# A change to a kernel

A Trainium2 kernel in Tile. Each change is traced through the code before it is run; then its result is given, and at the end why.

## The inputs

From the reference program:

~~~python
D_MODEL = 2048
BATCH = 1
SEQ = 512
DEPTH = 2
N_MIXERS = 2
GRID_W = 64
N_META = 16
NORM_EPS = 1e-6
ATTN_HEADS = 16
ATTN_KV_HEADS = 8
ATTN_GROUP = ATTN_HEADS // ATTN_KV_HEADS
ATTN_HEAD_DIM = 128
ATTN_WIDTH = ATTN_HEADS * ATTN_HEAD_DIM
ATTN_KV_WIDTH = ATTN_KV_HEADS * ATTN_HEAD_DIM
ATTN_IN = 2 * ATTN_WIDTH + 2 * ATTN_KV_WIDTH
Q_BLOCK = 128
ROPE_THETA = 10000.0
ROPE_AXIS_DIM = ATTN_HEAD_DIM // 2
GLA_HEADS = 4
GLA_KEY_DIM = D_MODEL // 2
GLA_VALUE_DIM = D_MODEL
GLA_HEAD_K = GLA_KEY_DIM // GLA_HEADS
GLA_HEAD_V = GLA_VALUE_DIM // GLA_HEADS
GLA_GATE_RANK = 16
GLA_GATE_NORMALIZER = 16.0
GLA_CHUNK = 64
GLA_IN = 2 * GLA_KEY_DIM + 2 * GLA_VALUE_DIM + 2 * GLA_GATE_RANK
N_ATTN_LAYERS = (DEPTH + 1) // 2
N_GLA_LAYERS = DEPTH // 2
kernel_name = "hybrid_attn_gla_interleaved_encoder"
_drawn_inputs = setup_inputs
def setup_inputs(seed: int = 0) -> dict:
    key = jax.random.key(seed)
    ks = jax.random.split(key, 13)
    f32 = jnp.float32
    nrm = lambda k, shape, scale: jax.random.normal(k, shape, f32) * scale
    return {
        "x": nrm(ks[0], (BATCH, SEQ, D_MODEL), 1.0),
        "meta_tokens": nrm(ks[1], (N_META, D_MODEL), 1.0),
        "pre_norm": 1.0 + nrm(ks[2], (DEPTH, D_MODEL), 0.02),
        "post_norm": 1.0 + nrm(ks[3], (DEPTH, D_MODEL), 0.02),
        "attn_w_in": nrm(ks[4], (N_ATTN_LAYERS, D_MODEL, ATTN_IN), D_MODEL ** -0.5),
        "attn_q_norm": 1.0 + nrm(ks[5], (N_ATTN_LAYERS, ATTN_HEAD_DIM), 0.02),
        "attn_k_norm": 1.0 + nrm(ks[6], (N_ATTN_LAYERS, ATTN_HEAD_DIM), 0.02),
        "attn_w_out": nrm(ks[7], (N_ATTN_LAYERS, ATTN_WIDTH, D_MODEL), ATTN_WIDTH ** -0.5),
        "gla_w_in": nrm(ks[8], (N_GLA_LAYERS, D_MODEL, GLA_IN), D_MODEL ** -0.5),
        "gla_gk_up": nrm(ks[9], (N_GLA_LAYERS, 2, GLA_GATE_RANK, GLA_KEY_DIM), GLA_GATE_RANK ** -0.5),
        "gla_gk_bias": nrm(ks[10], (N_GLA_LAYERS, 2, GLA_KEY_DIM), 0.1),
        "gla_o_norm": 1.0 + nrm(ks[11], (N_GLA_LAYERS, GLA_HEAD_V), 0.02),
        "gla_w_out": nrm(ks[12], (N_GLA_LAYERS, GLA_VALUE_DIM, D_MODEL), GLA_VALUE_DIM ** -0.5),
    }
def setup_inputs(seed=0):
    import zlib
    import numpy as np
    out = dict(_drawn_inputs(seed))
    spreads = {}
    factors = {'attn_k_norm': 2.782, 'gla_o_norm': 4.811}
    for name, (base, spread) in spreads.items():
        noise = np.random.default_rng([zlib.crc32(name.encode()), seed]).standard_normal(out[name].shape)
        drawn = base * np.exp(spread * noise) if base else spread * noise
        out[name] = __import__('jax').numpy.asarray(drawn.astype(out[name].dtype))
    for name, factor in factors.items():
        out[name] = (out[name] * factor).astype(out[name].dtype)
    return out
~~~

## The kernel

This version passes the check below. Parts that the changes do not touch are left out, as marked.

~~~python
import heapq
from itertools import chain
from contextlib import ExitStack
import concourse.bass as bass
import concourse.tile as tile
from concourse import bass_utils, mybir
from concourse.masks import make_identity
from concourse._compat import with_exitstack
F32 = mybir.dt.float32
F32R = mybir.dt.float32r
I32 = mybir.dt.int32
AF = mybir.ActivationFunctionType
ALU = mybir.AluOpType
AX = mybir.AxisListType
PSUM = bass.MemoryType.PSUM
DRAM = bass.MemoryType.DRAM
P = 128
D = 2048
KT = D // P
SEQ = 512
META = 16
T = SEQ + META
HALF = T // 2
EPS = 1e-6
HALVES = ((0, HALF), (HALF, T))
REAL = ((0, SEQ),)
HEADS = 16
KV = 8
G_HEADS = 4
SCALE = 128 ** -0.5
AHEAD = 400
SLOTS = (2.8, 3.5, 3.5, 3.5, 3.5, 3.5, 3.5, 2.6)
class Clock:
    def __init__(self):
        self.t, self.n, self.heap = 0.0, 0, []
    def after(self, dt, fn):
        self.n += 1
        heapq.heappush(self.heap, (self.t + dt, self.n, fn))
    def pop(self):
        t, _, fn = heapq.heappop(self.heap)
        self.t = max(self.t, t)
        fn()
    def step(self, cost):
        end = self.t + cost
        while self.heap and self.heap[0][0] <= end:
            self.pop()
        self.t = max(self.t, end)
    def drive(self, gen):
        h = {"done": False}
        def go():
            try:
                dt = next(gen)
            except StopIteration:
                h["done"] = True
                return
            self.after(dt, go)
        self.after(0.0, go)
        return h
    def finish(self, *hs):
        while not all(h["done"] for h in hs):
            self.pop()
    def flush(self):
        while self.heap:
            self.pop()
# ... lines 65 to 70 left out
):
    nc = tc.nc
    V, A, G, PE = nc.vector, nc.scalar, nc.gpsimd, nc.tensor
    clk = Clock()
    def pool(stack, name, bufs=1, **kw):
        return stack.enter_context(tc.tile_pool(name=name, bufs=bufs, reuse_waits="tile", **kw))
    const = pool(ctx, "const")
    scratch = pool(ctx, "scratch", space=DRAM)
    upool = pool(ctx, "upool")
    wpool = pool(ctx, "wpool", 3)
    ps_p = pool(ctx, "ps_p", 3, space=PSUM)
    h0_d = scratch.tile([KT, P, T], F32, name="h0_d")
    og_d = scratch.tile([KT, P, T], F32, name="og_d")
    h1_d = scratch.tile([4, P, D], F32, name="h1_d")
    with tc.high_priority():
        A.preload_act_table_set("natural_log_exp_and_others")
    ident = const.tile([P, P], F32, name="ident")
    make_identity(nc, ident)
    ones = const.tile([P, P], F32, name="ones")
    V.memset(ones, 1.0)
    ones_r = const.tile([P, P], F32R, name="ones_r")
    V.tensor_copy(ones_r, ones)
    rows = const.tile([P, P], F32, name="rows")
    rows0 = const.tile([KT, P], F32, name="rows0")
    G.memset(rows, 0.0)
    cols = const.tile([P, P], F32, name="cols")
    nc.sync.dma_start(out=rows0, in_=pre_norm[0].rearrange("(r p) -> r p", p=P))
    def col(i):
        return cols[:, i:i + 1]
    PRE, POST, BIAS, ONORM, QN, KN = 0, 32, 64, 80, 84, 85
    uh = upool.tile([P, KT, T], F32R, name="uh")
    ul = upool.tile([P, KT, T], F32R, name="ul")
    def split(hi, lo, src):
        A.copy(hi, src)
        V.tensor_tensor(lo, src, hi.bitcast(F32), op=ALU.subtract)
    def rsqrt_inplace(t):
        A.activation(t, t, AF.Ln)
        A.activation(t, t, AF.Exp, scale=-0.5)
    def sigmoid(o, g):
        A.activation(o, g, AF.Exp, scale=-1.0)
        A.activation(o, o, AF.Ln, bias=1.0)
        A.activation(o, o, AF.Exp, scale=-1.0)
    def weights(src, ahead=AHEAD, queue=nc.sync):
        n = src.shape[-1]
        with tc.high_priority(ahead):
            raw = wpool.tile([P, 1024], F32, tag="wraw", name="wraw", bufs=2)
            hi = wpool.tile([P, 1024], F32R, tag="whi", name="whi")
            lo = wpool.tile([P, 1024], F32R, tag="wlo", name="wlo")
            queue.dma_start(out=raw.rearrange("p (k n) -> p k n", n=n), in_=src)
            split(hi, lo, raw)
        return hi.rearrange("p (k n) -> p k n", n=n), lo.rearrange("p (k n) -> p k n", n=n)
    def three(ps, wh, wl, k, a, b, first, last):
        PE.matmul(ps, wh, uh[:, k, a:b], start=first, stop=False)
        PE.matmul(ps, wh, ul[:, k, a:b], start=False, stop=False)
        PE.matmul(ps, wl, uh[:, k, a:b], start=False, stop=last)
    def project(src, c0, parts, evac, last_k=None):
        ws = [weights(src[:, k0:k0 + 8, c0:c0 + P]) for k0 in (0, 8)]
        for a, b in parts:
            ps = ps_p.tile([P, 512], F32, tag="pp", name="pp")[:, :b - a]
            for k in range(KT):
                wh, wl = ws[k // 8]
                three(ps, wh[:, k % 8], wl[:, k % 8], k, a, b, k == 0, k == KT - 1)
                clk.step(3 * (b - a + 7) / 2400)
                if last_k and (a, b) == parts[-1]:
                    last_k(k)
            evac(ps, a, b)
    def group(srcs, accs, extra, ahead=AHEAD, halves=0, units=None):
        units = units or {}
        order = [(k, p) for p in (0, 1) for k in range(halves)] + [(k, None) for k in range(halves, KT)]
        for k, part in order:
            for i, (src, c0, n) in enumerate(srcs):
                nk = 1024 // n
                if k % nk == 0 and (i, k // nk) not in units:
                    units[i, k // nk] = weights(src[:, k:k + nk, c0:c0 + n], ahead)
            extra(k, part)
            for ps, i, off, a, b in accs:
                if part is not None and (a, b) != HALVES[part]:
                    continue
                wh, wl = units[i, k // (1024 // srcs[i][2])]
                kk = k % (1024 // srcs[i][2])
                three(ps, wh[:, kk, off:off + P], wl[:, kk, off:off + P], k, a, b, k == 0, k == KT - 1)
                clk.step(3 * (b - a + 7) / 2400)
    w_in0 = attn_w_in[0].rearrange("(k p) n -> p k n", p=P)
    w_out0 = attn_w_out[0].rearrange("(k p) n -> p k n", p=P)
    w_in1 = gla_w_in[0].rearrange("(k p) n -> p k n", p=P)
    w_out1 = gla_w_out[0].rearrange("(k p) n -> p k n", p=P)
    TOK = [(t, t * P, P if t < 4 else META) for t in range(5)]
    l0 = ExitStack()
    ps0 = ExitStack()
    c0 = pool(l0, "c0")
    cos = c0.tile([P, T], F32, name="cos")
    sin = c0.tile([P, T], F32, name="sin")
    rrow = c0.tile([P, T], F32, name="rrow")
    erow = c0.tile([P, T], F32, name="erow")
    rcol = c0.tile([P, 5], F32, name="rcol")
    wk = pool(l0, "wk0", 2)
    def take(wcol):
        qw = wk.tile([P, T], F32, tag="qw", name="qw")
        sq = wk.tile([P, T], F32, tag="sq", name="sq", bufs=1)
        def evac(ps, a, b):
            A.activation(qw[:, a:b], ps, AF.Copy, scale=wcol)
            A.activation(sq[:, a:b], ps, AF.Square)
        return qw, sq, evac
    def rope(qw, sq, outs, ps_t):
        qs = wk.tile([P, T], F32, tag="qs", name="qs", bufs=1)
# ... lines 176 to 178 left out
        sh = wk.tile([P, T], F32R, tag="sh", name="sh", bufs=1)
        sl = wk.tile([P, T], F32R, tag="sl", name="sl", bufs=1)
        split(sh, sl, sq)
        f = sq
        G.tensor_tensor(qw, qw, cos, op=ALU.mult)
        G.tensor_tensor(qs, qs, sin, op=ALU.mult)
        def late():
            for a, b in HALVES:
                ps = ps_t.tile([P, 512], F32, tag="t", name="ssq")[:, :b - a]
                PE.matmul(ps, ones_r, sh[:, a:b], start=True, stop=False)
                PE.matmul(ps, ones_r, sl[:, a:b], start=False, stop=True)
                V.scalar_tensor_tensor(f[:, a:b], ps, 1.0 / P, erow[:, a:b], op0=ALU.mult, op1=ALU.add)
            rsqrt_inplace(f)
            V.tensor_tensor(qw, qw, qs, op=ALU.add)
            V.tensor_tensor(qw, qw, f, op=ALU.mult)
            for hi, lo, a, b in outs:
                split(hi, lo, qw[:, a:b])
        clk.after(3.7, late)
    def qk_tiles():
        kh = wk.tile([P, T], F32R, tag="kh", name="kh")
        kl = wk.tile([P, T], F32R, tag="kl", name="kl")
        qh = wk.tile([P, 2 * T], F32R, tag="qh", name="qh")
        ql = wk.tile([P, 2 * T], F32R, tag="ql", name="ql")
        outs = ([(kh, kl, 0, T)], [(qh[:, :T], ql[:, :T], 0, T)],
                [(qh[:, Q1:], ql[:, Q1:], 0, SEQ), (qh[:, T:Q1], ql[:, T:Q1], SEQ, T)])
        return (qh, ql, kh, kl), outs
# ... lines 205 to 208 left out
    ps_g = pool(st, "ps_g", space=PSUM)
    ps_t = pool(st, "ps_t", 2, space=PSUM)
    xt = sp.tile([P, 4, D], F32, name="xt")
    xm = sp.tile([META, D], F32, name="xm")
    xs = [xt[:, t] for t in range(4)] + [xm]
    x_v = x[0].rearrange("(t p) d -> p t d", p=P)
    def load_x(c, n):
        nc.sync.dma_start(out=xt[:, :, c:c + n], in_=x_v[:, :, c:c + n])
# ... lines 217 to 219 left out
    for i, (si, off) in enumerate(((0, 0), (1, 0), (1, P))):
        for j, (a, b) in enumerate(HALVES):
            n = 2 * i + j
            if n < 3:
                ps = ps_p.tile([P, 512], F32, tag="pp", name="pp")
            else:
                ps = ps_g.tile([P, 512], F32, name=f"g{n}")
# ... lines 227 to 229 left out
    with tc.high_priority():
        ct = accs[-1][0]
        PE.transpose(ct[:, :KT], rows0, ident[:KT, :KT])
        pre0 = sp.tile([P, KT], F32, name="pre0")
# ... lines 234 to 236 left out
    for src, r0, n in vec:
        flat = src.rearrange("a b c -> (a b c)") if len(src.shape) == 3 else src.rearrange("a b -> (a b)")
        nc.gpsimd.dma_start(out=rows[r0:r0 + n, :], in_=flat.rearrange("(r p) -> r p", p=P))
    def meta():
        mt = ps_t.tile([P, 512], F32, tag="t", name="mt")[:, :KT * META].rearrange("p (k m) -> p k m", m=META)
        for k in range(KT):
            PE.transpose(mt[:, k], xm[:, k * P:(k + 1) * P], ident[:META, :META])
        h0m = sp.tile([P, KT, META], F32, name="h0m")
        V.tensor_copy(h0m, mt)
        nc.gpsimd.dma_start(out=h0_d[:, :, SEQ:].rearrange("k p m -> p k m"), in_=h0m)
        um = sp.tile([P, KT, META], F32, name="um")
        V.tensor_tensor(um, h0m, pre0.unsqueeze(2).broadcast_to([P, KT, META]), op=ALU.mult)
        split(uh[:, :, SEQ:], ul[:, :, SEQ:], um)
    ss = sp.tile([P, 5], F32, name="ss")
    ssq = sp.tile([P, 5, 4], F32, name="ssq")
    V.memset(ssq, 1.0)
    def start_k(k):
        pt = ps_t.tile([P, 512], F32, tag="t", name="pt")
# ... lines 255 to 259 left out
        h0 = s2.tile([P, SEQ], F32, tag="h0", name="h0", bufs=6)
# ... lines 261 to 266 left out
    def square(q, t):
        n, c = TOK[t][2], q * 512
        junk = s2.tile([P, 512], F32, tag="h0", name="junk", bufs=6)
        V.scalar_tensor_tensor(junk[:n], xs[t][:, c:c + 512], 1.0, xs[t][:, c:c + 512],
                               op0=ALU.mult, op1=ALU.mult, accum_out=ssq[:n, t, q:q + 1])
    accs.sort(key=lambda acc: acc[3])
    def start(k, _):
        for at, c, n in ((0, 256, 256), (0, 512, 512), (2, 1024, 512), (5, 1536, 512)):
            if at == k:
                load_x(c, n)
                if c == 256:
                    nc.sync.dma_start(out=xm, in_=meta_tokens)
        if k == 0:
            start_k(0)
            clk.after(0.9, meta)
        if k + 1 < KT:
            start_k(k + 1)
    group([(w_in0, 2048, P), (w_in0, 0, 256)], accs, start, 0, units=unit0)
    ct = ps_t.tile([P, 512], F32, tag="t", name="ct")
    PE.transpose(ct[:, :P], rows, ident)
    V.tensor_copy(cols, ct[:, :P])
    first, first_outs = qk_tiles()
    def taken(i):
        qw, sq, evac = take(col(QN if i else KN))
        for j, ps, a, b in banks:
            if j == i:
                evac(ps, a, b)
        return qw, sq
    head0 = taken(0)
    V.reduce_sum(ss, ssq, axis=AX.X)
# ... lines 297 to 299 left out
    for t, c, n in TOK:
        dg = s2.tile([P, P], F32, tag="dg", name="dg")
        V.tensor_scalar(dg, ident, ss[:, t:t + 1], None, op0=ALU.mult)
        mrow = ps_t.tile([P, 512], F32, tag="t", name="mrow")[:, :n]
        PE.matmul(mrow, ones, dg[:, :n], start=True, stop=True)
        V.tensor_copy(rrow[:, c:c + n], mrow)
    V.tensor_scalar(erow, rrow, EPS, None, op0=ALU.mult)
# ... lines 307 to 316 left out
    ps_t = pool(ps0, "ps_t0", 2, space=PSUM)
    ps_o = pool(ps0, "ps_o", space=PSUM)
    NP = 3
    REP = 80
    pn_bufs = [pb.tile([P, T + REP], F32, name=f"pn{i}") for i in range(NP)]
    for t in pn_bufs:
        G.memset(t, 0.0)
    vm_bufs = [pb.tile([REP, P], F32R, name=f"vm{i}") for i in range(2)]
# ... lines 325 to 327 left out
    def values(g):
        vh = wa.tile([P, 4, P], F32R, tag="vh", name="vh")
        vl = wa.tile([P, 4, P], F32R, tag="vl", name="vl")
        vm = vm_bufs[g % 2]
        vt = wa.tile([P, T], F32, tag="vt", name="vt", bufs=1)
        project(w_in0, 3072 + g * P, HALVES, lambda ps, a, b: A.copy(vt[:, a:b], ps))
        def late():
            ps = ps_t.tile([P, 512], F32, tag="t", name="vps")
# ... lines 336 to 342 left out
            pm = ps_t.tile([P, 512], F32, tag="t", name="vpm")[:META, :P]
# ... lines 344 to 351 left out
    def qkv(g):
        qk, outs = qk_tiles()
        for i, c in enumerate((2048 + g * P, 2 * g * P, (2 * g + 1) * P)):
            qw, sq, evac = take(col(KN if i == 0 else QN))
            project(w_in0, c, HALVES, evac)
            rope(qw, sq, outs[i], ps_t)
        return qk, values(g)
    def gate(h, last_k=None):
        gr = wa.tile([P, T], F32, tag="gr", name="gr", bufs=1)
        project(w_in0, 4096 + h * P, HALVES,
                lambda ps, a, b: V.tensor_tensor(gr[:, a:b], ps, rrow[:, a:b], op=ALU.mult), last_k)
        gs = wa.tile([P, T], F32, tag="gs", name="gs", bufs=2)
        sigmoid(gs, gr)
        G.tensor_tensor(gs, gs, gr, op=ALU.mult)
        return gs
    def softmax(n, qh, ql, kh, kl):
        s = ps_s.tile([P, 2, 512], F32, tag="s", name="s")[:n, :, :HALF]
# ... lines 369 to 372 left out
        mx = wa.tile([P, 1], F32, tag="mx", name="mx")[:n]
        sm = wa.tile([P, 1], F32, tag="sm", name="sm")[:n]
        V.reduce_max(mx, s, axis=AX.XY)
# ... lines 376 to 384 left out
    def transposed(pn, n, puts):
        pt = ps_t.tile([P, 512], F32, tag="t", name="pT").rearrange("p (t q) -> p t q", t=4)
        for t in range(4):
            PE.transpose(pt[:, t, :n], pn[:, t * P:(t + 1) * P], ident[:n, :n])
        pm = ps_t.tile([P, 512], F32, tag="t", name="pTm")[:REP]
        PE.transpose(pm[:, :n], pn[:, T:], ident[:n, :n])
        for (ph, pl, pmt), qc, c, m in puts:
            A.copy(ph[:, :, c:c + m], pt[:, :, qc:qc + m])
            V.tensor_tensor(pl[:, :, c:c + m], pt[:, :, qc:qc + m], ph[:, :, c:c + m].bitcast(F32), op=ALU.subtract)
            A.copy(pmt[:, c:c + m], pm[:, qc:qc + m])
            V.tensor_tensor(pmt[64:, c:c + m], pm[64:, qc:qc + m], pmt[64:, c:c + m].bitcast(F32), op=ALU.subtract)
    def p_tiles():
        ph = wa.tile([P, 4, 272], F32R, tag="ph", name="ph")
        pl = wa.tile([P, 4, 272], F32R, tag="pl", name="pl")
        pmt = wa.tile([REP, 272], F32R, tag="pmt", name="pmt")
        return ph, pl, pmt
    def weighted(pts, c, n, vv, o_sb):
        ph, pl, pmt = pts
        vh, vl, vm = vv
        o = ps_o.tile([P, 512], F32, tag="o", name="o")[:, :n]
        for t in range(4):
            PE.matmul(o, vh[:, t, :], ph[:, t, :n], start=(t == 0), stop=False)
            PE.matmul(o, vh[:, t, :], pl[:, t, :n], start=False, stop=False)
            PE.matmul(o, vl[:, t, :], ph[:, t, :n], start=False, stop=False)
        PE.matmul(o, vm, pmt[:, :n], start=False, stop=True)
        A.copy(o_sb[:, c:c + n], o)
# ... lines 411 to 440 left out
    def o_tiles():
        return [wa.tile([P, T], F32, tag="o", name="o_sb", bufs=4) for _ in range(2)]
# ... lines 443 to 446 left out
        att = clk.drive(attention(qk, vv, o_sb, SLOTS[g]))
# ... lines 448 to 459 left out
    last_gs = [gate(14)]
    slots = [wk.tile([P, T], F32, tag=tag, name="ogr", **kw) for tag, kw in
             (("qw", {}), ("qw", {}), ("qs", dict(bufs=1)), ("sq", dict(bufs=1)))]
    slots.append(wa.tile([P, T], F32, tag="vt", name="ogr", bufs=1))
    NS = len(slots)
    def load_og(k):
        if k < 14:
            nc.sync.dma_start(out=slots[k % NS], in_=og_d[k])
    def reload(k):
        if k < 14:
            og = slots[k % NS]
        else:
            if k == 14:
                clk.finish(att)
            og = o_sb[k - 14]
            V.tensor_tensor(og, og, last_gs[k - 14], op=ALU.mult)
        split(uh[:, k], ul[:, k], og)
        load_og(k + NS)
    for k in range(NS):
        load_og(k)
    EARLY = 4
    last_gs.append(gate(15, lambda k: reload(k - 10) if 10 <= k < 10 + EARLY else None))
    accs0, banks0 = [], []
    for m in range(2):
        for j, (a, b) in enumerate(HALVES):
            ps = (ps_t.tile([P, 512], F32, tag="t", name="po") if m and j else
                  ps_p.tile([P, 512], F32, tag="pp", name="pp"))[:, :b - a]
            accs0.append((ps, 0, m * P, a, b))
            banks0.append((m, ps, a, b))
    group([(w_out0, 0, 256)], accs0, lambda k, _: reload(k) if k >= EARLY else None)
    l0.close()
    c1 = pool(ctx, "c1")
    r1row = c1.tile([P, T], F32, name="r1row")
    r1col = c1.tile([P, 5], F32, name="r1col")
    lrs = [c1.tile([80, T], F32R, name=f"lr{d}") for d in range(2)]
    ups = c1.tile([80, 2, 1024], F32R, name="ups")
    kf = c1.tile([P, 2, T], F32, name="kf")
    qf = c1.tile([P, 2, SEQ], F32, name="qf")
    tr = ExitStack()
    tp = pool(tr, "tp")
    t2 = pool(tr, "t2", 2)
    hs = [tp.tile([P, T], F32, name=f"h{k}") for k in range(KT)]
    acc = tp.tile([P, T], F32, name="acc")
    r0 = tp.tile([P, T], F32, name="r0")
    wr = tp.tile([P, KT, 32], F32, name="wr")
    nc.gpsimd.dma_start(out=wr, in_=w_in1[:, :, 6144:6176])
    wl = tp.tile([P, KT, P], F32R, name="wl")
    G.memset(wl.bitcast(F32), 0.0)
    for d in range(2):
        split(wl[:, :, d * 32:d * 32 + 16], wl[:, :, 64 + d * 32:80 + d * 32], wr[:, :, d * 16:d * 16 + 16])
    ur = tp.tile([16, 2, 1024], F32, name="ur")
# ... lines 511 to 516 left out
    fold = tp.tile([P, 64], F32, name="fold")
    for r in (0, 64):
        V.tensor_copy(fold[r:r + 64], ident[r:r + 64, r:r + 64])
    def squares(m, ps, a, b):
        A.activation(hs[m][:, a:b], ps, AF.Copy, scale=col(POST + m))
        if m == 0:
            A.activation(acc[:, a:b], ps, AF.Square)
            return
        sq = t2.tile([P, 512], F32, tag="sq", name="sq")[:, :b - a]
        A.activation(sq, ps, AF.Square)
        if m < KT - 1:
            G.tensor_tensor(acc[:, a:b], acc[:, a:b], sq, op=ALU.add)
        return sq
    for m, ps, a, b in banks0:
        squares(m, ps, a, b)
    ps0.close()
    ps_g = pool(tr, "ps_g1", space=PSUM)
    ps_t = pool(tr, "ps_t1", space=PSUM)
    def mean_rsqrt(row, parts, a, b):
        ps = ps_t.tile([P, 512], F32, tag="t", name="ssq")[:, :b - a]
        for i, p in enumerate(parts):
            PE.matmul(ps, ones, p, start=(i == 0), stop=(i == len(parts) - 1))
        V.tensor_scalar(row[:, a:b], ps, 1.0 / D, EPS, op0=ALU.mult, op1=ALU.add)
        rsqrt_inplace(row[:, a:b])
    def residual(k, a, b):
        if a == 0:
            h0s[k] = t2.tile([P, T], F32, tag="h0", name="h0", bufs=6)
            nc.sync.dma_start(out=h0s[k], in_=h0_d[k])
        h, hi = hs[k][:, a:b], uh[:, k, a:b]
        V.tensor_tensor(h, h, r0[:, a:b], op=ALU.mult)
        (G if k % 2 else V).tensor_tensor(h, h, h0s[k][:, a:b], op=ALU.add)
        A.activation(hi, h, AF.Copy, scale=col(PRE + KT + k))
        V.scalar_tensor_tensor(ul[:, k, a:b], h, col(PRE + KT + k), hi.bitcast(F32), op0=ALU.mult, op1=ALU.subtract)
        if k == 0:
            A.activation(acc[:, a:b], h, AF.Square)
        else:
            sq = t2.tile([P, T], F32, tag="sq1", name="sq1")[:, :b - a]
            A.activation(sq, h, AF.Square)
            G.tensor_tensor(acc[:, a:b], acc[:, a:b], sq, op=ALU.add)
    accs1, banks1 = [], []
    for i in range(2):
        for a, b in HALVES:
            ps = ps_g.tile([P, 512], F32, name=f"g{i}{a}")[:, :b - a]
            accs1.append((ps, 0, i * P, a, b))
            banks1.append((i, ps, a, b))
    plr = [(ps_p.tile([P, 512], F32, tag="pp", name="plr")[:, :b - a], a, b) for a, b in HALVES]
    def low_rank(k, part):
        ahead(1)
        for ps, a, b in plr[slice(None) if part is None else slice(part, part + 1)]:
# ... lines 566 to 569 left out
        ps = (ps_p.tile([P, 512], F32, tag="pp", name="ht") if k % 2 else
              ps_t.tile([P, 512], F32, tag="t", name="ht"))
        for t in range(4):
            PE.transpose(ps[:, t * P:(t + 1) * P], hs[k][:, t * P:(t + 1) * P], ident)
        hb = t2.tile([P, 512], F32, tag="hb", name="hb")
        A.copy(hb, ps)
        nc.sync.dma_start(out=h1_d[:, :, k * P:(k + 1) * P].rearrange("t p c -> p t c"),
                            in_=hb.rearrange("p (t c) -> p t c", t=4))
    def evac(ps, a, b):
        sq = squares(m, ps, a, b)
        if m == KT - 1:
            if a == 0:
                clk.after(1.5, lambda: mean_rsqrt(r0, [acc[:, a:b], sq], a, b))
                clk.after(2.5, lambda: ahead(NA))
            else:
                clk.after(0.9, lambda: mean_rsqrt(r0, [acc[:, a:b], sq], a, b))
    NA, NB = 2, 6
    h0s = {}
    tasks = [(k, a, b) for a, b in HALVES for k in range(NB)] + [(k, 0, T) for k in range(NB, KT)]
    def ahead(n):
        for _ in range(n):
            if tasks:
                residual(*tasks.pop(0))
    for m in range(2, KT):
        project(w_out0, m * P, HALVES, evac)
    group([(w_in1, 1024, 256)], accs1, low_rank, halves=NB)
    for a, b in HALVES:
        mean_rsqrt(r1row, [acc[:, a:b]], a, b)
    def take_k(i, ps, a, b):
        V.tensor_tensor(kf[:, i, a:b], ps, r1row[:, a:b], op=ALU.mult)
    def take_q(i, ps, a, b):
        V.scalar_tensor_tensor(qf[:, i, a:b], ps, 1.0 / 16, r1row[:, a:b], op0=ALU.mult, op1=ALU.mult)
    lt = tp.tile([P, T], F32, name="lt")
    for ps, a, b in plr:
        V.tensor_tensor(lt[:, a:b], ps, r1row[:, a:b], op=ALU.mult)
    for i, ps, a, b in banks1:
        take_k(i, ps, a, b)
    project(w_in1, 0, REAL, lambda ps, a, b: take_q(0, ps, a, b))
    for a, b in HALVES:
        ps = ps_t.tile([P, 512], F32, tag="t", name="lrf")[:64, :b - a]
# ... lines 610 to 615 left out
    for t, c, n in TOK:
        ps = ps_t.tile([P, 512], F32, tag="t", name="rt")[:n, :P]
# ... lines 618 to 624 left out
    g2 = pool(l1, "g2", 2)
# ... lines 626 to 628 left out
    mask_f = cg.tile([P, P], F32, name="mask_f")
    mask_b = cg.tile([P, P], F32, name="mask_b")
    G.affine_select(out=mask_f, in_=ones, pattern=[[1, P]], compare_op=ALU.is_ge, fill=0.0, base=0, channel_multiplier=-1)
    G.affine_select(out=mask_b, in_=ones, pattern=[[-1, P]], compare_op=ALU.is_gt, fill=0.0, base=0, channel_multiplier=1)
    am = [cg.tile([80, 256], F32R, name=f"am{i}") for i in range(2)]
    vm = cg.tile([80, 512], F32R, name="vm")
    for t in am + [vm]:
        G.memset(t.bitcast(F32), 0.0)
    bf = c2.tile([P, 2, T], F32, name="bf")
    bb = c2.tile([P, 2, SEQ], F32, name="bb")
    cf = cg.tile([P, 2, 5, 2], F32, name="cf")
    cb = cg.tile([P, 2, 4, 2], F32, name="cb")
    vh = cg.tile([P, 4, 512], F32R, name="vh")
    vl = cg.tile([P, 4, 512], F32R, name="vl")
    gs = cg.tile([P, 4, SEQ], F32, name="gs")
    ah = [cg.tile([P, 4, 256], F32R, name=f"ah{i}") for i in range(2)]
    al = [cg.tile([P, 4, 256], F32R, name=f"al{i}") for i in range(2)]
    V.memset(bb[:, :, 0:1], 0.0)
    MID = 64
    def gates(h):
        one = ones[:, 0:1].broadcast_to([P, SEQ])
        for d in range(2):
            parts = HALVES if d == 0 else REAL
            n = T if d == 0 else SEQ
            for i in range(2):
                z = g2.tile([P, T], F32, tag="z", name="z", bufs=1)[:, :n]
                e = g2.tile([P, T], F32, tag="e", name="e", bufs=1)[:, :n]
                for a, b in parts:
                    ps = ps_m.tile([P, 512], F32, tag="m", name="pz")[:, :b - a]
# ... lines 658 to 677 left out
    def decayed(src, b, cc, j, sgn, c, n, what):
        full = {"q": 256, "k": P, "km": META}[what]
        e = g2.tile([P, 2, full], F32, tag=f"e{what}", name=f"e{what}")[:, :, :n]
# ... lines 681 to 687 left out
        hi = g2.tile([P, 2, full], F32R, tag=f"h{what}", name=f"h{what}")[:, :, :n]
        lo = g2.tile([P, 2, full], F32R, tag=f"l{what}", name=f"l{what}")[:, :, :n]
        split(hi, lo, e)
        return hi, lo
    def matmuls(ps, kk, qq):
        for i in range(2):
            PE.matmul(ps, kk[0][:, i], qq[0][:, i], start=(i == 0), stop=False)
            PE.matmul(ps, kk[0][:, i], qq[1][:, i], start=False, stop=False)
            PE.matmul(ps, kk[1][:, i], qq[0][:, i], start=False, stop=(i == 1))
    def scores(slot):
# ... lines 698 to 709 left out
        for item in todo + [None]:
# ... lines 711 to 719 left out
            if prev is not None:
                (half_, d_, j_, c_, n_, last_), (kk, qq) = prev
                if d_ == "m":
                    ps = ps_s.tile([P, 512], F32, tag="s", name="sm")[:META, :256]
# ... lines 724 to 727 left out
                else:
                    ps = ps_s.tile([P, 512], F32, tag="s", name="ss")[:, c_ - 256 * half_:c_ - 256 * half_ + n_]
                    matmuls(ps, kk, qq)
                    pend[d_] = ps
                    if last_:
                        f, b = pend.pop("f", None), pend.pop("b", None)
                        src = f if b is None else b
                        if f is not None and b is not None:
                            at = g2.tile([P, 256], F32, tag="at", name="at", bufs=1)
# ... lines 737 to 746 left out
    def outputs(h, slot):
        for half in range(2):
            i0 = half * 256
            ogs = [g2.tile([P, 2, 256], F32, tag="eq", name="og") for _ in range(2)]
            acc = g2.tile([P, 512], F32, tag="acc", name="acc", bufs=1)
            for d2 in range(2):
                o = ps_o.tile([P, 2, 256], F32, tag="o", name="o")
# ... lines 754 to 765 left out
                else:
                    sq = g2.tile([P, T], F32, tag="e", name="sq", bufs=1)[:, :512]
# ... lines 768 to 772 left out
            ps = ps_m.tile([P, 512], F32, tag="m", name="sso")[:, :256]
            yield 1.0
            PE.matmul(ps, ones, acc[:, :256], start=True, stop=True)
            r = g2.tile([P, 256], F32, tag="r", name="r", bufs=1)
# ... lines 777 to 786 left out
    def value_tile(h, i):
        vt = g2.tile([P, T], F32, tag="vt", name="vt", bufs=1)
        project(w_in1, 2048 + h * 512 + i * P, HALVES, lambda ps, a, b: A.copy(vt[:, a:b], ps))
        dv = slice(i * P, (i + 1) * P)
        def late():
            ps = ps_m.tile([P, 512], F32, tag="m", name="vps")
            for t in range(4):
                PE.transpose(ps[:, t * P:(t + 1) * P], vt[:, t * P:(t + 1) * P], ident)
            for t in range(4):
                pst = ps[:, t * P:(t + 1) * P]
                A.activation(vh[:, t, dv], pst, AF.Copy, scale=r1col[:, t:t + 1])
                V.scalar_tensor_tensor(vl[:, t, dv], pst, r1col[:, t:t + 1], vh[:, t, dv].bitcast(F32),
                                       op0=ALU.mult, op1=ALU.subtract)
        def later():
            pm = ps_m.tile([P, 512], F32, tag="m", name="vpm")[:META, :P]
            PE.transpose(pm, vt[:, SEQ:T], ident)
            rm = r1col[:META, 4:5]
            A.activation(vm[0:META, dv], pm, AF.Copy, scale=rm)
            A.activation(vm[64:64 + META, dv], pm, AF.Copy, scale=rm)
            V.scalar_tensor_tensor(vm[32:32 + META, dv], pm, rm, vm[0:META, dv].bitcast(F32),
                                   op0=ALU.mult, op1=ALU.subtract)
        clk.after(1.4, late)
        clk.after(6, later)
    def gate_tile(h, i, last_k=None):
        gr = g2.tile([P, SEQ], F32, tag="gr", name="gr", bufs=1)
        project(w_in1, 4096 + h * 512 + i * P, REAL,
                lambda ps, a, b: V.tensor_tensor(gr, ps, r1row[:, a:b], op=ALU.mult), last_k)
        sigmoid(gs[:, i], gr)
        V.scalar_tensor_tensor(gs[:, i], gs[:, i], col(ONORM + i), gr, op0=ALU.mult, op1=ALU.mult)
    EARLY1 = 5
    wp = [bf[:, 0, :SEQ], bf[:, 1, :SEQ], bb[:, 0], bb[:, 1]]
    def load_og1(k):
        if k < 12:
            nc.sync.dma_start(out=slots1[k % len(slots1)], in_=og_d[k][:, :SEQ])
    def reload1(k):
        split(uh[:, k, :SEQ], ul[:, k, :SEQ], slots1[k % len(slots1)])
        load_og1(k + len(slots1))
    for h in range(G_HEADS):
# ... lines 825 to 837 left out
        for i in range(4):
            if h == G_HEADS - 1 and i == 3:
                clk.finish(sc)
                slots1 = [kf[:, 0, :SEQ], kf[:, 1, :SEQ], qf[:, 0], qf[:, 1]]
                slots1.append(g2.tile([P, T], F32, tag="z", name="ogr", bufs=1)[:, :SEQ])
                slots1.append(g2.tile([P, T], F32, tag="vt", name="ogr", bufs=1)[:, :SEQ])
# ... lines 844 to 853 left out
    pv = clk.drive(outputs(G_HEADS - 1, 3.6))
    def token_group(n, banks, on_k=None, evac=None):
        ns = slice(n * 512, (n + 1) * 512)
        units = {}
# ... lines 858 to 872 left out
    banks = [ps_p.tile([P, 512], F32, tag="pp", name="pp") for _ in range(3)]
    banks.append(ps_s.tile([P, 512], F32, tag="s", name="pf"))
# ... lines 875 to 878 left out
    h1 = [fp.tile([P, D], F32, name=f"h1_{t}") for t in range(4)]
    y = [fp.tile([P, D], F32, name=f"y{t}") for t in range(4)]
    for t in range(4):
        nc.gpsimd.dma_start(out=h1[t], in_=h1_d[t])
    ss = fp.tile([P, 4, 4], F32, name="ss")
    rt = fp.tile([P, 4], F32, name="rt")
    def take_y(n, t, ps):
        ns = slice(n * 512, (n + 1) * 512)
        junk = f2.tile([P, 512], F32, tag="junk", name="junk")
        A.activation(junk, ps, AF.Square, accum_out=ss[:, t, n:n + 1])
        if n == 3:
            V.reduce_sum(rt[:, t:t + 1], ss[:, t], axis=AX.X)
            V.tensor_scalar(rt[:, t:t + 1], rt[:, t:t + 1], 1.0 / D, EPS, op0=ALU.mult, op1=ALU.add)
        V.tensor_tensor(y[t][:, ns], ps, wp[n], op=ALU.mult)
    def finish_token(t, ps):
        take_y(3, t, ps)
        r = rt[:, t:t + 1]
        rsqrt_inplace(r)
        for n in range(4):
            ns = slice(n * 512, (n + 1) * 512)
            V.scalar_tensor_tensor(y[t][:, ns], y[t][:, ns], r, h1[t][:, ns], op0=ALU.mult, op1=ALU.add)
            nc.sync.dma_start(out=out[0, t * P:(t + 1) * P, ns], in_=y[t][:, ns])
    for t, ps in enumerate(banks):
        take_y(0, t, ps)
    s_, o_, m_, p_ = (ps_s, "s"), (ps_o, "o"), (ps_m, "m"), (ps_p, "pp")
    for n, own in ((1, (s_, o_, o_, m_)), (2, (p_, p_, p_, s_)), (3, (s_, o_, o_, m_))):
        banks = [p.tile([P, 512], F32, tag=tag, name="f") for p, tag in own]
        token_group(n, banks, evac=finish_token if n == 3 else None)
# ... lines 907 to 910 left out
_INS = ['x', 'meta_tokens', 'pre_norm', 'post_norm', 'attn_w_in', 'attn_q_norm', 'attn_k_norm', 'attn_w_out',
        'gla_w_in', 'gla_gk_up', 'gla_gk_bias', 'gla_o_norm', 'gla_w_out']
_OUTS = [((1, SEQ, D), 'float32')]
def _rope_tables():
    import numpy as np
    pos = np.arange(SEQ)
    inv = np.float32(10000.0) ** (-np.arange(0, 64, 2, dtype=np.float32) / np.float32(64))
    ang = np.zeros((P, T), np.float32)
    d = np.arange(P)
    axis = np.where((d < 64)[:, None], (pos // 64)[None, :], (pos % 64)[None, :]).astype(np.float32)
    ang[:, :SEQ] = axis * inv[d % 32][:, None]
    sign = np.where(d % 64 < 32, -1.0, 1.0).astype(np.float32)[:, None]
    return np.cos(ang).astype(np.float32), (np.sin(ang) * sign).astype(np.float32)
def kernel(**inputs):
# ... lines 925 to 933 left out
    for name, a in given:
        arrays[f"in_{name}_dram"] = a
        args.append(nc.dram_tensor(f"in_{name}_dram", a.shape, _mybir.dt.from_np(a.dtype), kind="ExternalInput").ap())
    for i, (shape, dtype) in enumerate(_OUTS):
        dt = _mybir.dt.from_np(_np.dtype(dtype))
        args.append(nc.dram_tensor(f"out_{i}_dram", shape, dt, kind="ExternalOutput").ap())
# ... lines 940 to 944 left out
~~~

## The check

Each version is built for the chip and then run in the instruction-level simulator with its race detector on. The run must end, and the outputs must be finite and agree with the reference within bounds. A version can fail by a data race, a semaphore race, a deadlock, NaN or inf, wrong values, a read of memory that it has not written, or a refusal by the build. The simulator fills memory that was never written with NaN and refuses most reads of bytes that still belong to an earlier tile. Tile gives a tile its slot at its first write; tiles of one tag take their slots in the order in which the code first writes them, while other ready work may be reordered; a deadlock over slots is found when the kernel is built.

## Change 1, to the kernel above

~~~diff
--- before.py
+++ after.py
@@ -29,6 +29,7 @@
 G_HEADS = 4
 SCALE = 128 ** -0.5
 AHEAD = 400
+RAWS = 6
 SLOTS = (2.8, 3.5, 3.5, 3.5, 3.5, 3.5, 3.5, 2.6)
 class Clock:
     def __init__(self):
@@ -150,6 +151,63 @@
                 kk = k % (1024 // srcs[i][2])
                 three(ps, wh[:, kk, off:off + P], wl[:, kk, off:off + P], k, a, b, k == 0, k == KT - 1)
                 clk.step(3 * (b - a + 7) / 2400)
+    def split_neg(hi, lo, src):
+        A.activation(hi, src, AF.Copy, scale=-1.0)
+        V.scalar_tensor_tensor(lo, src, -1.0, hi.bitcast(F32), op0=ALU.mult, op1=ALU.subtract)
+    def split_w(raw, ahead=AHEAD):
+        with tc.high_priority(ahead):
+            hi = wpool.tile([P, 1024], F32R, tag="whi", name="whi")
+            lo = wpool.tile([P, 1024], F32R, tag="wlo", name="wlo")
+            split(hi, lo, raw)
+        return hi.rearrange("p (k n) -> p k n", n=P), lo.rearrange("p (k n) -> p k n", n=P)
+    class Pair:
+        def __init__(self, src, c0, rawp, ahead=2 * AHEAD):
+            self.src, self.c0, self.rawp, self.ahead, self.raw = src, c0, rawp, ahead, {}
+        def block(self, i, j):
+            if (i, j) not in self.raw:
+                with tc.high_priority(self.ahead):
+                    t = (wpool.tile([P, 1024], F32, tag="wraw", name="wraw", bufs=2) if j else
+                         self.rawp.tile([P, 1024], F32, tag="sraw", name="sraw", bufs=RAWS))
+                    c = self.c0 + i * P
+                    nc.sync.dma_start(out=t.rearrange("p (k n) -> p k n", n=P), in_=self.src[:, 8 * j:8 * j + 8, c:c + P])
+                self.raw[i, j] = t
+            return self.raw[i, j]
+        def sums(self):
+            a11, a21, a22 = self.block(0, 0), self.block(1, 0), self.block(1, 1)
+            with tc.high_priority(self.ahead):
+                self.s1 = self.rawp.tile([P, 1024], F32, tag="sraw", name="s1", bufs=RAWS)
+                G.tensor_tensor(self.s1, a21, a22, op=ALU.add)
+                G.tensor_tensor(a21, a11, a21, op=ALU.add)
+            self.block(0, 1)
+        def weights(self, n):
+            if n == 1:
+                return split_w(self.block(0, 0))
+            if n == 6:
+                a11 = self.block(0, 0)
+                with tc.high_priority(self.ahead):
+                    G.tensor_tensor(a11, a11, self.s1, op=ALU.add)
+                return split_w(a11)
+            if n == 2:
+                return split_w(self.block(0, 1))
+            if n == 7:
+                return split_w(self.block(1, 0))
+            if n == 5:
+                return split_w(self.s1)
+            if n == 4:
+                return split_w(self.block(1, 1))
+            a12 = self.block(0, 1)
+            with tc.high_priority(self.ahead):
+                G.tensor_tensor(a12, a12, self.block(0, 0), op=ALU.add)
+            return split_w(a12)
+    def product(w, u):
+        (wh, wl), (bh, bl) = w, u
+        ps = ps_p.tile([P, 512], F32, tag="pp", name="pp")[:, :HALF]
+        for k in range(8):
+            PE.matmul(ps, wh[:, k], bh[:, k], start=(k == 0), stop=False)
+            PE.matmul(ps, wh[:, k], bl[:, k], start=False, stop=False)
+            PE.matmul(ps, wl[:, k], bh[:, k], start=False, stop=(k == 7))
+            clk.step(3 * (HALF + 14) / 2400)
+        return ps
     w_in0 = attn_w_in[0].rearrange("(k p) n -> p k n", p=P)
     w_out0 = attn_w_out[0].rearrange("(k p) n -> p k n", p=P)
     w_in1 = gla_w_in[0].rearrange("(k p) n -> p k n", p=P)
@@ -461,46 +519,174 @@
     slots = [wk.tile([P, T], F32, tag=tag, name="ogr", **kw) for tag, kw in
              (("qw", {}), ("qw", {}), ("qs", dict(bufs=1)), ("sq", dict(bufs=1)))]
     slots.append(wa.tile([P, T], F32, tag="vt", name="ogr", bufs=1))
+    slots = [t[:, a:b] for t in slots for a, b in HALVES]
     NS = len(slots)
-    def load_og(k):
+    def load_a(k):
         if k < 14:
-            nc.sync.dma_start(out=slots[k % NS], in_=og_d[k])
-    def reload(k):
+            nc.sync.dma_start(out=slots[k % NS], in_=og_d[k][:, :HALF])
+    def reload_a(k):
         if k < 14:
             og = slots[k % NS]
         else:
-            if k == 14:
-                clk.finish(att)
             og = o_sb[k - 14]
             V.tensor_tensor(og, og, last_gs[k - 14], op=ALU.mult)
-        split(uh[:, k], ul[:, k], og)
-        load_og(k + NS)
+            nc.gpsimd.dma_start(out=og_d[k], in_=og)
+            og = og[:, :HALF]
+        split(uh[:, k, :HALF], ul[:, k, :HALF], og)
+        load_a(k + NS)
     for k in range(NS):
-        load_og(k)
-    EARLY = 4
-    last_gs.append(gate(15, lambda k: reload(k - 10) if 10 <= k < 10 + EARLY else None))
-    accs0, banks0 = [], []
-    for m in range(2):
-        for j, (a, b) in enumerate(HALVES):
-            ps = (ps_t.tile([P, 512], F32, tag="t", name="po") if m and j else
-                  ps_p.tile([P, 512], F32, tag="pp", name="pp"))[:, :b - a]
-            accs0.append((ps, 0, m * P, a, b))
-            banks0.append((m, ps, a, b))
-    group([(w_out0, 0, 256)], accs0, lambda k, _: reload(k) if k >= EARLY else None)
+        load_a(k)
+    last_gs.append(gate(15, lambda k: reload_a(k - 2) if 2 <= k < 10 else None))
+    NX = 4
+    def half_weights(m, j):
+        return weights(w_out0[:, 8 * j:8 * j + 8, m * P:(m + 1) * P])
+    B11, B21 = [(uh[:, k:k + 8, :HALF], ul[:, k:k + 8, :HALF]) for k in (0, 8)]
+    B22, T1 = [(uh[:, k:k + 8, HALF:], ul[:, k:k + 8, HALF:]) for k in (8, 0)]
+    early = []
+    for i in range(3):
+        early.append(product(half_weights(2 * i, 0), B11))
+        for k in (8 + 2 * i, 9 + 2 * i):
+            reload_a(k)
+    clk.finish(att)
+    reload_a(14)
+    reload_a(15)
+    clk.flush()
     l0.close()
+    ps0.close()
+    tr = ExitStack()
+    ps_g = pool(tr, "ps_g1", 4, space=PSUM)
+    ps_t = pool(tr, "ps_t1", space=PSUM)
+    arp = pool(ctx, "ar", side="right")
+    acc = arp.tile([P, T], F32, name="acc")
+    r0 = arp.tile([P, T], F32, name="r0")
+    so = ExitStack()
+    sop = pool(so, "sop", side="right")
+    so2 = pool(so, "so2", 2, side="right")
+    T2, T3, T4 = [tuple(sop.tile([P, 8, HALF], F32R, name=f"t{i}{w}") for w in "hl") for i in (2, 3, 4)]
+    y_d = scratch.tile([KT, P, T], F32, name="y_d")
+    def sums_of(j):
+        o1 = so2.tile([P, T], F32, tag="og", name="o1")
+        o2 = so2.tile([P, T], F32, tag="og", name="o2")
+        nc.sync.dma_start(out=o1, in_=og_d[j])
+        nc.sync.dma_start(out=o2, in_=og_d[j + 8])
+        (b11, b12), (b21, b22) = [[o[:, a:b] for a, b in HALVES] for o in (o1, o2)]
+        d1, d2, d3, d4 = [so2.tile([P, HALF], F32, tag=f"d{i}", name=f"d{i}", bufs=1) for i in range(4)]
+        G.tensor_tensor(d1, b12, b11, op=ALU.subtract)
+        G.tensor_tensor(d2, d1, b22, op=ALU.subtract)
+        G.tensor_tensor(d3, b22, b12, op=ALU.subtract)
+        G.tensor_tensor(d4, d2, b21, op=ALU.add)
+        split(B22[0][:, j], B22[1][:, j], b22)
+        split_neg(T1[0][:, j], T1[1][:, j], d1)
+        split(T2[0][:, j], T2[1][:, j], d2)
+        split(T3[0][:, j], T3[1][:, j], d3)
+        split_neg(T4[0][:, j], T4[1][:, j], d4)
+    p1s, ys = {}, {}
+    def piece():
+        return so2.tile([P, HALF], F32, tag="y", name="y", bufs=NX + 6)
+    def take_p1(i, ps):
+        p1s[i] = so2.tile([P, HALF], F32, tag="p1", name="p1", bufs=NX)
+        A.copy(p1s[i], ps)
+    def take_c11(i, ps):
+        ys[2 * i, 0] = piece()
+        V.tensor_tensor(ys[2 * i, 0], ps, p1s[i], op=ALU.add)
+    todo0 = list(range(8))
+    for i in range(3):
+        take_p1(i, early[i])
+    for i in range(3, NX):
+        take_p1(i, product(half_weights(2 * i, 0), B11))
+        sums_of(todo0.pop(0))
+    for i in range(NX):
+        take_c11(i, product(half_weights(2 * i, 1), B21))
+        for j in [todo0.pop(0) for _ in range(-(-len(todo0) // (NX - i)))]:
+            sums_of(j)
+    def done(m, j, first=False, last=None):
+        a, b = HALVES[j]
+        y = ys.pop((m, j))
+        if first:
+            A.activation(acc[:, a:b], y, AF.Square)
+        elif last is None:
+            sq = so2.tile([P, HALF], F32, tag="sq", name="sq", bufs=2)
+            A.activation(sq, y, AF.Square)
+            G.tensor_tensor(acc[:, a:b], acc[:, a:b], sq, op=ALU.add)
+        else:
+            sq = so2.tile([P, HALF], F32, tag=f"d{m % 2 + 2 * j}", name="sql", bufs=1)
+            A.activation(sq, y, AF.Square)
+            last.append(sq)
+        nc.gpsimd.dma_start(out=y_d[m][:, a:b], in_=y)
+    def mean_rsqrt(row, parts, a, b):
+        ps = ps_t.tile([P, 512], F32, tag="t", name="ssq")[:, :b - a]
+        for i, p in enumerate(parts):
+            PE.matmul(ps, ones, p, start=(i == 0), stop=(i == len(parts) - 1))
+        V.tensor_scalar(row[:, a:b], ps, 1.0 / D, EPS, op0=ALU.mult, op1=ALU.add)
+        rsqrt_inplace(row[:, a:b])
+    def residual(k, a, b):
+        if a == 0:
+            hs[k] = t2.tile([P, T], F32, tag="hk", name="hk", bufs=10)
+            nc.sync.dma_start(out=hs[k], in_=y_d[k])
+            h0s[k] = t2.tile([P, T], F32, tag="h0", name="h0", bufs=6)
+            nc.sync.dma_start(out=h0s[k], in_=h0_d[k])
+        h, hi = hs[k][:, a:b], uh[:, k, a:b]
+        V.scalar_tensor_tensor(h, h, col(POST + k), r0[:, a:b], op0=ALU.mult, op1=ALU.mult)
+        (G if k % 2 else V).tensor_tensor(h, h, h0s[k][:, a:b], op=ALU.add)
+        A.activation(hi, h, AF.Copy, scale=col(PRE + KT + k))
+        V.scalar_tensor_tensor(ul[:, k, a:b], h, col(PRE + KT + k), hi.bitcast(F32), op0=ALU.mult, op1=ALU.subtract)
+        if k == 0:
+            A.activation(acc[:, a:b], h, AF.Square)
+        else:
+            sq = t2.tile([P, T], F32, tag="sq1", name="sq1")[:, :b - a]
+            A.activation(sq, h, AF.Square)
+            G.tensor_tensor(acc[:, a:b], acc[:, a:b], sq, op=ALU.add)
+    def pair_products(i, last):
+        pr = Pair(w_out0, 2 * i * P, so2)
+        pr.sums()
+        if i >= NX:
+            take_p1(i, product(pr.weights(1), B11))
+        u2, u3, u4 = [so2.tile([P, HALF], F32, tag=f"u{n}", name=f"u{n}", bufs=1) for n in (2, 3, 4)]
+        V.tensor_tensor(u2, product(pr.weights(6), T2), p1s[i], op=ALU.add)
+        if i >= NX:
+            take_c11(i, product(pr.weights(2), B21))
+        V.tensor_tensor(u3, product(pr.weights(7), T3), u2, op=ALU.add)
+        ps = product(pr.weights(4), T4)
+        y = ys[2 * i + 1, 0] = piece()
+        V.scalar_tensor_tensor(y, ps, -1.0, u3, op0=ALU.mult, op1=ALU.subtract)
+        sa = [] if last else None
+        done(2 * i, 0, i == 0, sa)
+        done(2 * i + 1, 0, False, sa)
+        if last:
+            clk.after(1.2, lambda: mean_rsqrt(r0, [acc[:, :HALF], *sa], 0, HALF))
+        ps = product(pr.weights(5), T1)
+        y = ys[2 * i + 1, 1] = piece()
+        V.scalar_tensor_tensor(y, ps, -1.0, u3, op0=ALU.mult, op1=ALU.subtract)
+        V.tensor_tensor(u4, ps, u2, op=ALU.add)
+        sb = [] if last else None
+        done(2 * i + 1, 1, i == 0, sb)
+        ps = product(pr.weights(3), B22)
+        y = ys[2 * i, 1] = piece()
+        V.tensor_tensor(y, ps, u4, op=ALU.add)
+        done(2 * i, 1, False, sb)
+        if last:
+            mean_rsqrt(r0, [acc[:, HALF:], *sb], HALF, T)
+    NA, NB = 2, 6
+    hs, h0s = {}, {}
+    tasks = [(k, a, b) for a, b in HALVES for k in range(NB)] + [(k, 0, T) for k in range(NB, KT)]
+    def ahead(n):
+        for _ in range(n):
+            if tasks:
+                residual(*tasks.pop(0))
+    for i in range(8):
+        pair_products(i, i == 7)
+    clk.flush()
+    so.close()
     c1 = pool(ctx, "c1")
-    r1row = c1.tile([P, T], F32, name="r1row")
+    r1row = r0
     r1col = c1.tile([P, 5], F32, name="r1col")
     lrs = [c1.tile([80, T], F32R, name=f"lr{d}") for d in range(2)]
     ups = c1.tile([80, 2, 1024], F32R, name="ups")
     kf = c1.tile([P, 2, T], F32, name="kf")
     qf = c1.tile([P, 2, SEQ], F32, name="qf")
-    tr = ExitStack()
+    t2 = pool(tr, "t2", 2)
     tp = pool(tr, "tp")
-    t2 = pool(tr, "t2", 2)
-    hs = [tp.tile([P, T], F32, name=f"h{k}") for k in range(KT)]
-    acc = tp.tile([P, T], F32, name="acc")
-    r0 = tp.tile([P, T], F32, name="r0")
+    ahead(NA)
     wr = tp.tile([P, KT, 32], F32, name="wr")
     nc.gpsimd.dma_start(out=wr, in_=w_in1[:, :, 6144:6176])
     wl = tp.tile([P, KT, P], F32R, name="wl")
@@ -517,46 +703,10 @@
     fold = tp.tile([P, 64], F32, name="fold")
     for r in (0, 64):
         V.tensor_copy(fold[r:r + 64], ident[r:r + 64, r:r + 64])
-    def squares(m, ps, a, b):
-        A.activation(hs[m][:, a:b], ps, AF.Copy, scale=col(POST + m))
-        if m == 0:
-            A.activation(acc[:, a:b], ps, AF.Square)
-            return
-        sq = t2.tile([P, 512], F32, tag="sq", name="sq")[:, :b - a]
-        A.activation(sq, ps, AF.Square)
-        if m < KT - 1:
-            G.tensor_tensor(acc[:, a:b], acc[:, a:b], sq, op=ALU.add)
-        return sq
-    for m, ps, a, b in banks0:
-        squares(m, ps, a, b)
-    ps0.close()
-    ps_g = pool(tr, "ps_g1", space=PSUM)
-    ps_t = pool(tr, "ps_t1", space=PSUM)
-    def mean_rsqrt(row, parts, a, b):
-        ps = ps_t.tile([P, 512], F32, tag="t", name="ssq")[:, :b - a]
-        for i, p in enumerate(parts):
-            PE.matmul(ps, ones, p, start=(i == 0), stop=(i == len(parts) - 1))
-        V.tensor_scalar(row[:, a:b], ps, 1.0 / D, EPS, op0=ALU.mult, op1=ALU.add)
-        rsqrt_inplace(row[:, a:b])
-    def residual(k, a, b):
-        if a == 0:
-            h0s[k] = t2.tile([P, T], F32, tag="h0", name="h0", bufs=6)
-            nc.sync.dma_start(out=h0s[k], in_=h0_d[k])
-        h, hi = hs[k][:, a:b], uh[:, k, a:b]
-        V.tensor_tensor(h, h, r0[:, a:b], op=ALU.mult)
-        (G if k % 2 else V).tensor_tensor(h, h, h0s[k][:, a:b], op=ALU.add)
-        A.activation(hi, h, AF.Copy, scale=col(PRE + KT + k))
-        V.scalar_tensor_tensor(ul[:, k, a:b], h, col(PRE + KT + k), hi.bitcast(F32), op0=ALU.mult, op1=ALU.subtract)
-        if k == 0:
-            A.activation(acc[:, a:b], h, AF.Square)
-        else:
-            sq = t2.tile([P, T], F32, tag="sq1", name="sq1")[:, :b - a]
-            A.activation(sq, h, AF.Square)
-            G.tensor_tensor(acc[:, a:b], acc[:, a:b], sq, op=ALU.add)
     accs1, banks1 = [], []
     for i in range(2):
         for a, b in HALVES:
-            ps = ps_g.tile([P, 512], F32, name=f"g{i}{a}")[:, :b - a]
+            ps = ps_g.tile([P, 512], F32, tag="g", name="g")[:, :b - a]
             accs1.append((ps, 0, i * P, a, b))
             banks1.append((i, ps, a, b))
     plr = [(ps_p.tile([P, 512], F32, tag="pp", name="plr")[:, :b - a], a, b) for a, b in HALVES]
@@ -575,23 +725,6 @@
         A.copy(hb, ps)
         nc.sync.dma_start(out=h1_d[:, :, k * P:(k + 1) * P].rearrange("t p c -> p t c"),
                             in_=hb.rearrange("p (t c) -> p t c", t=4))
-    def evac(ps, a, b):
-        sq = squares(m, ps, a, b)
-        if m == KT - 1:
-            if a == 0:
-                clk.after(1.5, lambda: mean_rsqrt(r0, [acc[:, a:b], sq], a, b))
-                clk.after(2.5, lambda: ahead(NA))
-            else:
-                clk.after(0.9, lambda: mean_rsqrt(r0, [acc[:, a:b], sq], a, b))
-    NA, NB = 2, 6
-    h0s = {}
-    tasks = [(k, a, b) for a, b in HALVES for k in range(NB)] + [(k, 0, T) for k in range(NB, KT)]
-    def ahead(n):
-        for _ in range(n):
-            if tasks:
-                residual(*tasks.pop(0))
-    for m in range(2, KT):
-        project(w_out0, m * P, HALVES, evac)
     group([(w_in1, 1024, 256)], accs1, low_rank, halves=NB)
     for a, b in HALVES:
         mean_rsqrt(r1row, [acc[:, a:b]], a, b)
@@ -808,7 +941,7 @@
         clk.after(1.4, late)
         clk.after(6, later)
     def gate_tile(h, i, last_k=None):
-        gr = g2.tile([P, SEQ], F32, tag="gr", name="gr", bufs=1)
+        gr = acc[:, :SEQ]
         project(w_in1, 4096 + h * 512 + i * P, REAL,
                 lambda ps, a, b: V.tensor_tensor(gr, ps, r1row[:, a:b], op=ALU.mult), last_k)
         sigmoid(gs[:, i], gr)
~~~

### Trace

**1. Hunks in order.**
- `RAWS = 6`: buffer count of tag `sraw`.
- `split_neg`, `split_w`, `Pair`, `product`: tags `whi`/`wlo` (3), `wraw` (2), `sraw` (6) and PSUM tag `pp` (3).
- Reload: `slots` becomes 10 half tiles. `reload_a` fills only `uh/ul[:, k, :HALF]`, and `og_d[14]`, `og_d[15]` are now stored.
- After `l0.close()`: `ps0` closes earlier, `ps_g1` gets 4 buffers of one tag, new right-side pools `ar`, `sop`, `so2`, DRAM `y_d`, and seven products per pair.
- `residual` reads `y_d` into `hk` (10 buffers). `acc` and `r0` move to `ar`, and `r1row = r0`.
- Old `squares`, `evac` and the `project(w_out0, ...)` loop go. `gate_tile` uses `acc[:, :SEQ]` as `gr`.

**2. Is the algebra right?** Let Aij be the weight blocks (i = output tile of the pair, j = half of K) and Bij the activations (i = half of K, j = half of T). `sums` gives s1 = A21+A22 and a21 := A11+A21. `weights(6)` gives A11+s1, and `weights(3)` gives A12+A11+s1. These are Winograd's sums with the second row of A negated: s1 = -S1', A11+s1 = -S2', A11+A21 = S3', A12+A11+s1 = S4'.
On the right, d1 = B12-B11 = T1, d2 = d1-B22 = -T2, d3 = T3, d4 = d2+B21 = -T4. Stored are -T1 (`split_neg`), -T2, T3 and +T4 (`split_neg`).
Product 6 = (-S2')(-T2) = P6. Product 5 = (-S1')(-T1) = P5. Product 7 = P7, product 3 = P3. Product 4 = A22·T4 = -P4'. Hence -C21 = U3-P4' = u3+ps, and the code writes `ps * -1.0 - u3` = C21. C22 = -(u3+P5) is written the same way. C12 = ps3 + u4 with u4 = P5+u2. C11 = P1+P2. All four agree.

**3. In-place weight order.** For i >= 4 the calls run 1, 6, 2, 7, 4, 5, 3. Call 1 splits A11 before call 6 overwrites it. Call 2 splits A12 before call 3 adds to it. Call 3 reads `block(0, 0)` after call 6, as S4' needs. For i < 4, P1 and P2 come from `half_weights(2 * i, 0)` and `(2 * i, 1)`, columns 2iP, the same as `c0`.

**4. Does the earlier reload destroy columns gate 15 still reads?** `last_k` fires only on `parts[-1]` = (264, 528). At k=2 it calls `reload_a(0)`, at k=9 `reload_a(7)`, writing columns 0..263. The first part, which read those columns, is already traced, and the running part reads 264..527. Disjoint, with the WAR on the first part ordered by Tile.
Loads: 0..9 at the start, then `reload_a(0..3)` issues 10..13. Slot k%10 has been split by then. Loads of `og_d[12]` and `[13]` now come inside gate 15. Their stores lie among the omitted lines before `last_gs = [gate(14)]`, so their exact place is not shown; nothing printed puts them later.

**5. Data before first read.** Early product 0 needs B11, k 0..7: done in gate 15. The early loop reloads 8..13, then `clk.finish(att)` precedes 14 and 15, whose full rows go to `og_d`. B21 products come later. `sums_of(j)` reads `og_d[j]` and `og_d[j + 8]`, up to 15, all stored. Counts: one at i=3, then 2, 2, 2, 1, totalling 8. So every T1..T4 and B22 row is written before pair 0.

**6. PSUM.** `ps_p` 3 + `ps_g1` 4 + `ps_t1` 1 = 8 banks. The three `early` tiles hold all of `pp` until `take_p1`. Printed attention helpers use `ps_s`, `ps_t`, `ps_o`, and `take_p1(0..2)` precedes product 3, so no `pp` tile waits on a later one. In `pair_products` each result is read before two more products are traced. The Vector operations on `ps` have one PSUM tensor each, the limit the Trainium skill's PSUM page gives; Pool's new operations touch SBUF only.

**7. SBUF in the product phase.** Fixed: const 6·512 = 3072, `uh`+`ul` 67584, wpool 8192+12288+12288 = 32768; sum 103424. Right: `ar` 4224; `sop` 6·8448 = 50688. `so2`: og 4224, d 4224, p1 4224, y 10·1056 = 10560, sq 2112, u 3168, sraw 24576; sum 53088. Total 211424. The SBUF page gives about 208 KiB, about 212,800 bytes, so about 1,400 bytes remain. It fits, narrowly.

**8. Later phases.** Around `residual`: c1 about 20768, t2 42112 (hk 21120, h0 12672, sq1 4224, hb 4096), printed tp 20800, `ar` 4224; about 191328 with the fixed part. It was about 210208 before.
In the GLA phase c1 loses 2112 and g2 loses 2048, while `ar` adds 4224: net +64. Printed tiles there: 103424 + 20768 + 4224 + cg 46240 + c2 8320 + g2 29632 = 212608, leaving about 200. Omitted lines could add a tag, but it would have to fill the former margin to within 64 bytes. Nothing printed does so.

**9. Slot cycles?** `sraw`: three per pair (a11, a21, s1), so two pairs fit; pair i+2 waits for pair i's splits, which need nothing from i+2. `wraw`: a22, a12 per pair; the next a22 waits on call 4, the next a12 on call 3.
`y`: C11 of pairs 0..3, then three per pair. At pair 2 the first ten are used, but the C11 tiles of pairs 0 and 1 and finished pieces have been stored. Even with ys[7,0] waiting on ys[6,0], `done(6, 0)` does not need ys[7,0]. `p1`: p1s[4] follows p1s[0]'s last read in pair 0. No cycle appears.

**10. `hk` with 10 buffers.** Tasks: 22; calls of `low_rank`: 22; two are emitted ahead. hs[k], k >= 6, is task k+6, emitted at call k+4. hs[10] comes at call 14; hs[0] is transposed in the second part, call 6 at the latest. Reuse never needs a tile whose reads come later.

**11. Sums of squares.** Pair 0 writes `acc[:, :264]` by `done(0, 0, True)` and `acc[:, 264:]` by `done(1, 1, True)`; the other calls add. In pair 7 the last squares go into `d0`, `d1`, `d3`, `d2`, distinct. The delayed `mean_rsqrt` fires within product 5 (about 0.35 per step). `done` squares y without the post weight, and `residual` multiplies by `col(POST + k)` and `r0`: the old formula.

**12. `r1row = r0`, `gr = acc`.** All residual reads of `r0` are traced before `mean_rsqrt(r1row, ...)`, since tasks run ahead of calls. `acc` is last read by that call and later overwritten by gates. Both live in `ctx`. `outputs` has its own local `acc`.

**13. Pools.** The right stack closes so2, sop over `ar`; the left stack is c1, t2, tp. Each is last-in first-out. `clk.flush()` runs pending closures before `l0.close()` and `so.close()`. The old memory is handed over with Tile's waits. The `side` argument's behaviour is not documented here.

**14. Weighing.** No certain fault was found. The riskiest new access is the in-place chain on a11 and a12; `if n == 6` running after call 1 and before `a12, a12, self.block(0, 0)` closes it. The residual risk is space (about 1,400 and at most about 200 bytes free) and, less, a slot cycle. Winograd's rounding growth in split fp32 should stay small. The forecast is a pass.

Verdict before the run: it passes the check (chance of passing: 80 in 100).

### Result

The version passed the check. It also gave the right result on a Trainium2 chip.

## Why change 1 passed

A near version read memory that it had not written, or went out of bounds:

~~~text
RuntimeError: Attempt to read data for sbuf tensor t2h_9647 (id: 840) accessed memory that's potentially conflicting with
  - vl_7123 (line 388, id: 642)
~~~

From that version to this one:

~~~diff
--- before.py
+++ after.py
@@ -590,14 +590,14 @@
         ys[2 * i, 0] = piece()
         V.tensor_tensor(ys[2 * i, 0], ps, p1s[i], op=ALU.add)
+    todo0 = list(range(8))
     for i in range(3):
         take_p1(i, early[i])
     for i in range(3, NX):
         take_p1(i, product(half_weights(2 * i, 0), B11))
-        sums_of(i - 3)
+        sums_of(todo0.pop(0))
     for i in range(NX):
         take_c11(i, product(half_weights(2 * i, 1), B21))
-        sums_of(i + NX - 3)
-        if i == 2:
-            sums_of(7)
+        for j in [todo0.pop(0) for _ in range(-(-len(todo0) // (NX - i)))]:
+            sums_of(j)
     def done(m, j, first=False, last=None):
         a, b = HALVES[j]
~~~

The easiest place to break is the fill of the transformed activations. `product` reads all eight k-blocks, `for k in range(8)`, of T1, T2, T3, T4 and B22, while each `sums_of(j)` writes only one block of each.

With `NX = 4` the passing version keeps a list. One block goes at i = 3. `-(-len(todo0) // (NX - i))` then gives ceil(7/4) = 2, ceil(5/3) = 2, ceil(3/2) = 2 and 1. The total is 8, all traced before pair 0.

The near version calls `sums_of(i - 3)` once (0), `sums_of(i + NX - 3)` for 1, 2, 3, 4, and `sums_of(7)`. Blocks 5 and 6 are never written. The first product over these operands that is traced is `product(pr.weights(6), T2)`, so the read reaches bytes of `t2h` that still belong to `vl`. The message names exactly that pair; `vl` is likely the tile of `values`, whose pool closed with `l0`.

The rule comes from the check: the simulator refuses most reads of bytes that still belong to an earlier tile, and it refused this one. T1 and B22 lie in `uh`/`ul`, so their missing blocks would probably have held older values rather than raised this message (not run).

The algebra also holds: the signs of `split_neg` and of `ps * -1.0 - u3` reproduce the four output blocks.

The trace in hindsight. The forecast was right. Step 5 decided it: "one at i=3, then 2, 2, 2, 1, totalling 8" is the count the near version lacked. Step 14 named the in-place weight chain as riskiest, although the near version broke on coverage.

Step 9 is false in "then three per pair": pairs 4 to 7 take four, because `take_c11` also calls `piece()` there. The total is 4 + 12 + 16 = 32, and the pass shows no slot cycle.

The result settles the open space doubts (about 1,400 and at most about 200 bytes free), the `side` argument and the rounding. Steps 4, 6, 8 and 10 leaned partly on left-out lines: the `og_d` stores, attention, omitted tiles and `low_rank`.

To carry over. When block-wise fills are spread over a loop whose length is a tuning constant such as `NX`, list every index written with the real value and compare it with the range that the consuming matmul loop reads.
